# A change to a kernel

A Trainium2 kernel in raw Bass. Each change is traced through the code before it is run; then its result is given, and at the end why.

## The inputs

From the reference program:

~~~python
D_MODEL = 1024
BATCH = 1
SEQ = 1024
DEPTH = 1
HEAD_DIM = 64
N_Q_HEADS = 8
N_KV_HEADS = 2
GQ = N_Q_HEADS // N_KV_HEADS
WINDOW = 128
BLOCK = 128
ROPE_THETA = 10000.0
D_A = N_Q_HEADS * HEAD_DIM
D_KV = N_KV_HEADS * HEAD_DIM
CHUNK = 128
N_GROUPS = 4
D_B = D_MODEL // 2
GROUP_W = D_B // N_GROUPS
EPS = 1e-6
NEG = -1e30
SPLIT_SIZES = [D_A, D_KV, D_KV, D_A,
               D_B, D_B, D_B,
               2 * D_MODEL]
SPLIT_IDX = [int(s) for s in np.cumsum(SPLIT_SIZES)[:-1]]
D_IN = int(sum(SPLIT_SIZES))
DEPTH_2 = 2
PLE_DIM = 256
N_MIXERS = 2
GLA_HEADS = 4
GLA_KEY_DIM = D_MODEL // 2
GLA_VAL_DIM = D_MODEL
GLA_DK = GLA_KEY_DIM // GLA_HEADS
GLA_DV = GLA_VAL_DIM // GLA_HEADS
GLA_GATE_RANK = 16
GLA_GATE_NORMALIZER = 16.0
GLA_CHUNK = 64
GLA_IN = 2 * GLA_KEY_DIM + 2 * GLA_VAL_DIM + GLA_GATE_RANK
FOX_HEADS = 16
FOX_WIDTH = D_MODEL
FOX_HD = FOX_WIDTH // FOX_HEADS
FOX_BLOCK = 128
FOX_IN = 4 * FOX_WIDTH + FOX_HEADS
N_GLA = (DEPTH_2 + 1) // 2
def setup_inputs(seed=0):
    out = dict(first_inputs(seed))
    for name, value in second_inputs(seed + 1).items():
        if name != "x":
            out[name + "_2"] = value
    return out
def setup_inputs(seed=0):
    import zlib
    import numpy as np
    out = dict(_drawn_inputs(seed))
    spreads = {}
    factors = {'g_post': 2.891,
     'sinks': 8.0,
     'ln_v_g': 7.106,
     'ln_v_b': 8.0,
     'norm_mixer_2': 2.978,
     'gla_b_a_2': 2.836,
     'gla_o_norm_2': 6.101,
     'fox_q_norm_2': 8.0,
     'fox_k_norm_2': 8.0,
     'ple_norm_2': 8.0,
     'final_norm_2': 2.728}
    for name, (base, spread) in spreads.items():
        noise = np.random.default_rng([zlib.crc32(name.encode()), seed]).standard_normal(out[name].shape)
        drawn = base * np.exp(spread * noise) if base else spread * noise
        out[name] = __import__('jax').numpy.asarray(drawn.astype(out[name].dtype))
    for name, factor in factors.items():
        out[name] = (out[name] * factor).astype(out[name].dtype)
    return out
~~~

## The kernel

This version passes the check below. Parts that the changes do not touch are left out, as marked.

~~~python
from contextlib import ExitStack
import numpy as np
import concourse.bass as bass
from concourse import mybir
F32 = mybir.dt.float32
F32R = mybir.dt.float32r
I32 = mybir.dt.int32
ALU = mybir.AluOpType
ACT = mybir.ActivationFunctionType
AX = mybir.AxisListType
P = 128
D = 1024
S = 1024
KC = D // P
NB = S // P
HALF = 512
EPS = 1e-6
NEG = -1e30
SWA_HEADS, SWA_KV, HD = 8, 2, 64
# ... lines 20 to 22 left out
FOX_HEADS = 16
T_Q, T_K, T_V, T_G, T_VB, T_ZA, T_U, T_ZB = 0, 4, 5, 6, 22, 26, 30, 34
T_PJ, T_WO, T_LR, T_GLA, T_GO, T_PLE0 = 38, 46, 54, 55, 79, 87
T_F, T_FOX, T_FO, T_PLE1, N_TILES = 95, 96, 128, 136, 144
# ... lines 27 to 29 left out
U_F, U_FOX, U_FO, U_PLE1, N_UNITS = 115, 116, 148, 156, 172
# ... lines 31 to 36 left out
_at = 0
for _name, _n in _COLS:
    COL[_name] = (_at, _n)
    _at += _n
# ... lines 41 to 47 stand in the diff
    ctx = ExitStack()
    base = (nc.sbuf_base + 31) // 32 * 32
    KB = 1024
    def sb(name, shape, at, dt=F32):
        return nc.alloc_sbuf_tensor_at(name, shape, dt, offset=base + int(at * KB))
# ... lines 53 to 104 left out
    NM = sb("NM", [P, 2, 4], 204.0625)
    DEN = sb("DEN", [P, 2, 4], 204.125)
# ... lines 107 to 130 left out
    fox_c = nc.dram_tensor("fox_c", [FOX_HEADS, S], F32).ap()
    psG = ctx.enter_context(nc.psum_tensor("psG", [P, 4, HALF], F32))
    psA = ctx.enter_context(nc.psum_tensor("psA", [P, 4, HALF], F32))
    def unit(b):
        return psG[:, 2 * b:2 * b + 2, :].rearrange("p a f -> p (a f)")
    def pair(b):
        return psA[:, 2 * b:2 * b + 2, :].rearrange("p a f -> p (a f)")
    def mat(name):
        return MATS[:, MAT[name], :]
# ... lines 140 to 147 left out
    w_split = sem("w_split")
    tile_begun = sem("tile_begun")
    psum_full = sem("psum_full")
    a_free = sem("a_free")
    psum_free = sem("psum_free")
# ... lines 153 to 228 left out
    def sp_inputs(sp):
        sp.dma_start(COLS[:, :], cols).then_inc(consts_loaded, 16)
        sp.dma_start(MATS[:, :, :], mats).then_inc(consts_loaded, 16)
        sp.dma_start(SINK[:, :], rows[:, 0:8].to_broadcast([P, 8])).then_inc(consts_loaded, 16)
        sp.dma_start(POSI[:, :], pos.to_broadcast([P, S])).then_inc(pos_loaded, 16)
# ... lines 234 to 237 left out
    def sp_stream(sp):
        def load(t, i, first=False):
            if not first:
                sp.wait_ge(w_split, t - 1)
# ... lines 242 to 247 left out
    def pool_stream(pool):
        def cut(t, turn, i, first=False):
            pool.wait_ge(raw_loaded[i % RAW_SLOTS], turn * 32 + 16 * (i // RAW_SLOTS + 1))
            if not first:
                pool.wait_ge(tile_begun, t - 2)
            pool.sem_inc(wait_held, 1)
            nc.gpsimd.tensor_scalar(WH[:, i, :], RAW[:, i % RAW_SLOTS, :], 1.0, 0.0, ALU.mult, ALU.add).then_inc(w_high, 1)
            pool.wait_ge(w_high, t + 1)
            nc.gpsimd.tensor_tensor(WL[:, i, :], RAW[:, i % RAW_SLOTS, :], WH[:, i, :].bitcast(F32), ALU.subtract).then_inc(w_split, 1)
# ... lines 257 to 265 left out
    class Begin:
        def __init__(self, n):
            self.n = n
        def mark(self, ins):
            if self.n:
                ins.then_inc(tile_begun, 1)
                self.n -= 1
    def gemm(pe, t, u, slot, b, halves=(0, 1), kw=range(KC), ka=range(KC), begun=1, fill=None, free=True, release=False):
        if 0 in halves:
            pe.wait_ge(w_split, t + 1)
            if free:
                pe.wait_ge(psum_free, u - 1)
        mark = Begin(begun)
        def part(h, w, a, first, last):
            ws = slice(w * P, (w + 1) * P)
            xs = slice(h * HALF, (h + 1) * HALF)
            f, l = three(psG[:, 2 * b + h, :], WH[:, slot, ws], WL[:, slot, ws], AH[:, a, xs], AL[:, a, xs], first, last)
            mark.mark(f)
            return l
        kk = list(zip(kw, ka))
        if fill is None and not release:
            for h in halves:
                for n, (w, a) in enumerate(kk):
                    l = part(h, w, a, n == 0, n == len(kk) - 1)
        else:
            for n, (w, a) in enumerate(kk):
                if fill is not None:
                    pe.wait_ge(a_ready, KC * fill + a + 1)
                for h in halves:
                    l = part(h, w, a, n == 0, n == len(kk) - 1)
                if release and n < KC - 1:
                    l.then_inc(a_free, 1)
        if 1 in halves:
            l.then_inc(psum_full, 1)
    def gemm_slices(pe, t, u, slot, b, fill=None, begins=0, free=True):
        mark = Begin(1)
        order = [(h, c) for h in range(2) for c in range(KC)] if fill is None else [(h, c) for c in range(KC) for h in range(2)]
        def cut(h, c):
            if (h, c) == order[0]:
                pe.wait_ge(w_split, t + 1)
                if free:
                    pe.wait_ge(psum_free, u - 1)
            if fill is not None and h == 0:
                pe.wait_ge(a_ready, KC * fill + c + 1)
            ws, xs = slice(c * P, (c + 1) * P), slice(h * HALF, (h + 1) * HALF)
            f, l = three(psG[:, 2 * b + h, :], WH[:, slot, ws], WL[:, slot, ws], AH[:, c, xs], AL[:, c, xs], c == 0, c == KC - 1)
            if order.index((h, c)) >= begins:
                mark.mark(f)
            if (h, c) == order[-1]:
                l.then_inc(psum_full, 1)
# ... lines 316 to 318 left out
    def side_by_side(first, second, fill, free=True):
# ... lines 320 to 329 left out
            l = nc.tensor.matmul(psA[:, 2, at + n:at + n + 1], src[:, n * P:(n + 1) * P], mat("ones")[:, 0:1], start=True, stop=True)
        return l
    LO, HI = slice(0, HALF), slice(HALF, S)
# ... lines 333 to 336 left out
            l = nc.tensor.matmul(psA[:, 2, at + n:at + n + 1], src[:, s:s + P], mat("ones")[:, 0:1], start=True, stop=True)
# ... lines 338 to 348 left out
            l = nc.tensor.transpose(psA[:, h, n * P:(n + 1) * P], RC[:, m:m + 1].to_broadcast([P, P]), mat("ident"))
        return l
    def half_cut(out, slot, c, cols):
        ws = slice(c * P, (c + 1) * P)
        return three(out, WH[:, slot, ws], WL[:, slot, ws], AH[:, c, cols], AL[:, c, cols], c == 0, c == KC - 1)
# ... lines 354 to 444 left out
            l = nc.tensor.transpose(psA[:, n // 4, (n % 4) * P:(n % 4 + 1) * P], RC[:, n:n + 1].to_broadcast([P, P]), mat("ident"))
# ... lines 446 to 462 left out
            l = nc.tensor.matmul(ada_out(i)[0][:, n:n + 1], ASUM[i][:, n * P:(n + 1) * P], mat("ones")[:, 0:1], start=True, stop=True)
# ... lines 464 to 480 left out
            l = nc.tensor.transpose(psA[:, n // 4, (n % 4) * P:(n % 4 + 1) * P], M2[:, n * P:(n + 1) * P], mat("ident"))
# ... lines 482 to 509 left out
                        l = nc.tensor.transpose(psA[:, 2 + hf, j * P:(j + 1) * P], PR[:, i % 2, j, hf * P:(hf + 1) * P], mat("ident"))
# ... lines 511 to 570 left out
        def tile(j, i, fill=None):
# ... lines 572 to 576 left out
    def pe_out(pe, t0, u0, fill, begun=0, release=False):
# ... lines 578 to 625 left out
    def act_swa(act):
        def cut(n, b):
            for r in range(2):
                hs = slice(64 * r, 64 * r + 64)
                nc.scalar.activation(QX[hs, b, r, :, :], Q[hs, :, bass.ds(n * P, P)], ACT.Copy)
            nc.scalar.activation(VSH[:, b, :, :], V[:, bass.ds(n, 2), :], ACT.Copy)
            for r in range(2):
                hs = slice(64 * r, 64 * r + 64)
                for half in range(2):
                    l = nc.scalar.activation(SKA[64 * half:64 * half + 64, b, r, :], K[hs, bass.ds(n * P, 2 * P)], ACT.Copy)
            l.then_inc(qs_high, 1)
        def body(it, first, last=False):
            for i in range(4):
# ... lines 639 to 646 left out
                for j in range(4):
                    nc.scalar.activation(PR[:, i % 2, j, :], psA[:, j // 2, (j % 2) * 256:(j % 2 + 1) * 256], ACT.Exp,
                                         bias=NM[:, i % 2, j:j + 1], accum_out=DEN[:, i % 2, j:j + 1])
# ... lines 650 to 895 left out
    def dve_swa(dve):
        def cut(n, b):
            dve.wait_ge(qs_high, n + 1)
            for r in range(2):
                hs, to = slice(64 * r, 64 * r + 64), slice(64 * (1 - r), 64 * (1 - r) + 64)
                nc.vector.tensor_tensor(QX[to, b, r, :, :], Q[hs, :, bass.ds(n * P, P)], QX[hs, b, r, :, :].bitcast(F32), ALU.subtract)
            nc.vector.tensor_tensor(VSL[:, b, :, :], V[:, bass.ds(n, 2), :], VSH[:, b, :, :].bitcast(F32), ALU.subtract)
            for r in range(2):
                hs = slice(64 * r, 64 * r + 64)
                l = nc.vector.tensor_tensor(SKB[hs, b, r, :], K[hs, bass.ds(n * P, 2 * P)], SKA[hs, b, r, :].bitcast(F32), ALU.subtract)
            l.then_inc(qs_ready, 1)
# ... lines 907 to 1029 left out
        def fill(j, cols, spread, base, tn, high, ready):
            def low(j):
                dve.wait_ge(high, base[1] + j + 1)
                nc.vector.tensor_tensor(AL[:, j, cols], TN[:, j % 2, cols], AH[:, j, cols].bitcast(F32), ALU.subtract).then_inc(ready, 1)
            if j < KC:
                if j >= 2:
                    dve.wait_ge(ready, base[1] + j - 1)
                nc.vector.scalar_tensor_tensor(TN[:, j % 2, cols], X[:, j, cols], col("norm0", j), spread, ALU.mult, ALU.mult).then_inc(tn, 1)
            if j:
                dve.wait_ge(tn, base[0] + j)
                low(j - 1)
# ... lines 1041 to 1139 left out
    alink = achain.link
# ... lines 1141 to 1172 left out
                l = nc.tensor.transpose(psA[:, 2 + g % 2, at:at + P], OT[:, b, d * P:(d + 1) * P], mat("ident"))
# ... lines 1174 to 1181 left out
            l = nc.tensor.matmul(psA[:, n // 4, (n % 4) * P:(n % 4 + 1) * P], LAH[:, n, :], mat("decay_sum"), start=True, stop=True)
# ... lines 1183 to 1191 left out
            l = nc.tensor.transpose(psA[:, 2 + n // 4, (n % 4) * P:(n % 4 + 1) * P], KF[:, n * P:(n + 1) * P], mat("ident"))
# ... lines 1193 to 1209 left out
        def fill(n):
            for _ in range(n):
                if queue:
                    queue.pop(0)()
# ... lines 1214 to 1523 left out
    def pe_ple_halves(pe, layer, t0, u0):
# ... lines 1525 to 1532 left out
        for i in range(KC):
            j, cols, b = step(i)
            full = half_full if i < 4 else psum_full
            if i < 4:
                pe.wait_ge(w_split, t0 + j + 1)
            free(i, 0)
            for c in range(KC):
                f, l = half_cut(psG[:, gate + b, :], (t0 + j) % 4, c, cols)
                if c == 0 and (i == 0 or i > 4):
                    f.then_inc(tile_begun, 1)
# ... lines 1543 to 1554 left out
    def pe_hi_sums(pe, k):
        pe.wait_ge(sq_used, sq_base(k + 1))
        pe_half_sums(RS, 1, 8)[1].then_inc(sum_full, 1)
# ... lines 1558 to 1560 left out
    def pe_ple(pe, layer, t0, u0, f, k):
        for j in range(WHOLE):
# ... lines 1563 to 1578 left out
            l.then_inc(psum_full, 1)
        pe_ple_halves(pe, layer, t0, u0)
    def act_ple(act, layer, u0, k, e):
# ... lines 1582 to 1585 left out
        for i in range(4):
            j, cols, b = step(i)
            act.wait_ge(half_free, 4 + 8 * layer + 2 * i + 1)
            nc.scalar.activation(SG[:, b, LO], SG[:, b, LO], ACT.Sigmoid).then_inc(lo_sg, 1)
# ... lines 1590 to 1594 left out
            nc.scalar.activation(SQ[:, b, LO], X[:, j, LO], ACT.Square).then_inc(lo_squares, 1)
        act.wait_ge(lo_sums, SUM_FROM + layer + 1)
        act_half_root(0, psA[:, 2, 0:4]).then_inc(lo_root, 1)
        def gate_hi(j):
            act.wait_ge(psum_free, u0 + 2 * j + 1)
            nc.scalar.activation(SG[:, j % 2, HI], SG[:, j % 2, HI], ACT.Sigmoid).then_inc(sg_ready, 1)
        def square_hi(j):
            act.wait_ge(x_upd, KC * e + j + 1)
            act.wait_ge(sq_used, sq_base(k) + j - 2)
            nc.scalar.activation(SQ[:, j % 2, HI], X[:, j, HI], ACT.Square).then_inc(sq_ready, 1)
        def fill(n):
            if layer == 0:
                act.wait_ge(lo_tn, FILL_FROM + n + 1)
                nc.scalar.activation(AH[:, n, LO], TN[:, n % 2, LO], ACT.Copy).then_inc(lo_high, 1)
# ... lines 1609 to 1628 left out
        if layer == 0:
            for n in range(KC):
                act.wait_ge(tn_ready, KC * 2 + n + 1)
                nc.scalar.activation(AH[:, n, HI], TN[:, n % 2, HI], ACT.Copy).then_inc(a_high, 1)
    def dve_ple(dve, layer, u0, k, e):
        gate, prod = 2 * (u0 % 2), 2 * ((u0 + 1) % 2)
        lo, hi = psA[:, 0, :], psA[:, 1, :]
        def add_lo(i):
# ... lines 1637 to 1641 left out
            nc.vector.tensor_tensor(RS[:, LO], RS[:, LO], SQ[:, i % 2, LO], ALU.add).then_inc(lo_added, 1)
        def add_hi(j):
            dve.wait_ge(sq_ready, KC * k + j + 1)
            dve.wait_ge(sq_used, sq_base(k) + j - 1)
            nc.vector.tensor_tensor(RS[:, HI], RS[:, HI], SQ[:, j % 2, HI], ALU.add).then_inc(sq_used, 1)
        def gate_lo(i):
            j, cols, b = step(i)
# ... lines 1649 to 1653 left out
            nc.vector.tensor_tensor(SG[:, b, LO], psG[:, gate + b, :], RSB[:, LO], ALU.mult).then_inc(half_free, 1)
        def prod_lo(i):
            j, cols, b = step(i)
            dve.wait_ge(lo_sg, 4 * layer + i + 1)
            dve.wait_ge(half_full, 4 + 8 * layer + 2 * i + 2)
            nc.vector.tensor_tensor(SG[:, b, LO], psG[:, prod + b, :], SG[:, b, LO], ALU.mult).then_inc(half_free, 1)
            dve.wait_ge(half_free, 4 + 8 * layer + 2 * i + 2)
            nc.vector.tensor_tensor(X[:, j, LO], X[:, j, LO], SG[:, b, LO], ALU.add).then_inc(lo_upd, 1)
        def gate_hi(j):
            dve.wait_ge(psum_full, u0 + 2 * j + 1)
            dve.wait_ge(x_upd, KC * e + j - 1)
            nc.vector.tensor_tensor(SG[:, j % 2, HI], psG[:, gate + j % 2, :], RSB[:, HI], ALU.mult).then_inc(psum_free, 1)
        def prod_hi(j):
            dve.wait_ge(sg_ready, KC * layer + j + 1)
            dve.wait_ge(psum_full, u0 + 2 * j + 2)
            nc.vector.tensor_tensor(SG[:, j % 2, HI], psG[:, prod + j % 2, :], SG[:, j % 2, HI], ALU.mult).then_inc(psum_free, 1)
            dve.wait_ge(psum_free, u0 + 2 * j + 2)
            nc.vector.tensor_tensor(X[:, j, HI], X[:, j, HI], SG[:, j % 2, HI], ALU.add).then_inc(x_upd, 1)
        def low(n, cols, high, ready, at):
            dve.wait_ge(high, at + n + 1)
            nc.vector.tensor_tensor(AL[:, n, cols], TN[:, n % 2, cols], AH[:, n, cols].bitcast(F32), ALU.subtract).then_inc(ready, 1)
        def first(n):
            if layer:
                if n < KC:
                    nc.vector.scalar_tensor_tensor(X[:, n, LO], X[:, n, LO], col("final", n), lo, ALU.mult, ALU.mult).then_inc(x_final, 1)
                return
            if n < KC:
                if n >= 2:
                    dve.wait_ge(lo_ready, FILL_FROM + n - 1)
                nc.vector.scalar_tensor_tensor(TN[:, n % 2, LO], X[:, n, LO], col("norm1", n), lo, ALU.mult, ALU.mult).then_inc(lo_tn, 1)
# ... lines 1684 to 1687 left out
        for j in range(WHOLE):
            dve.wait_ge(psum_full, u0 + 2 * j + 1)
# ... lines 1690 to 1693 left out
            dve.wait_ge(psum_full, u0 + 2 * j + 2)
# ... lines 1695 to 1734 left out
        if layer:
            for n in range(KC):
                nc.vector.scalar_tensor_tensor(X[:, n, HI], X[:, n, HI], col("final", n), hi, ALU.mult, ALU.mult).then_inc(x_final, 1)
            return
        for n in range(KC):
            if n >= 2:
                dve.wait_ge(a_ready, KC * 6 + n - 1)
            nc.vector.scalar_tensor_tensor(TN[:, n % 2, HI], X[:, n, HI], col("norm1", n), hi, ALU.mult, ALU.mult).then_inc(tn_ready, 1)
            if n:
                dve.wait_ge(tn_ready, KC * 2 + n)
                low(n - 1, HI, a_high, a_ready, KC * 6)
        dve.wait_ge(tn_ready, KC * 2 + KC)
        low(KC - 1, HI, a_high, a_ready, KC * 6)
    PAIRS = FOX_HEADS // 2
# ... lines 1749 to 1755 stand in the diff
    CB = sb("CB", [P, 2, S], 208)
    FDR = sb("FDR", [P, HALF], 212)
    JUNK = sb("JUNK", [P, 2, S], 216, mybir.dt.bfloat16)
    LF = sb("LF", [P, S], 216)
# ... lines 1760 to 1777 stand in the diff
    Q_AT, K_AT = [1, 2, 3, 5], [13, 14, 15, 21]
    assert Q_AT[0] > filled(16) and K_AT[0] > filled(32)
    f_min = sem("f_min")
    f_log = sem("f_log")
    f_ready = sem("f_ready")
    f_turned = sem("f_turned")
    f_high = sem("f_high")
    nct_ready = sem("nct_ready")
    fset_ready = sem("fset_ready")
    fsq_ready = sem("fsq_ready")
# ... lines 1788 to 1791 left out
    fn_done = sem("fn_done")
# ... lines 1793 to 1795 left out
    fdup_ready = sem("fdup_ready")
    fkb_ready = sem("fkb_ready")
    c_stored = sem("c_stored")
    cb_loaded = [sem(f"cb_loaded{r}") for r in range(2)]
    fv_turned = sem("fv_turned")
    fv_high = sem("fv_high")
    fv_ready = sem("fv_ready")
    fs_full = sem("fs_full")
    fmax_ready = sem("fmax_ready")
    fm_full = sem("fm_full")
    fm_ready = sem("fm_ready")
    ft_full = sem("ft_full")
    fexp_done = sem("fexp_done")
# ... lines 1809 to 1813 left out
    def fox_buf(x):
        return unit((U_FOX + x) % 2)
    def head_rows(r):
# ... lines 1817 to 1824 stand in the diff
        return r, h, n, lo, (h + 1) * HALF - lo
    N_KEPT, FOX_BEGUN = 2, 4
    N_FOX_CUT = KC - 1
# ... lines 1828 to 1832 left out
    def pe_fox_begun(pe, j):
        b = (U_FO + j) % 2
        def cut(c, h):
            if c == 0 and h == 0:
                pe.wait_ge(w_split, T_FO + j + 1)
                if j < N_KEPT:
                    pe.wait_ge(psum_free, U_FO + j - 1)
                else:
                    pe.wait_ge(kept_read, j - N_KEPT + 1)
            if j == 0 and h == 0:
                pe.wait_ge(a_ready, KC * 7 + c + 1)
            ws, xs = slice(c * P, (c + 1) * P), slice(h * HALF, (h + 1) * HALF)
            f, l = three(psG[:, 2 * b + h, :], WH[:, j, ws], WL[:, j, ws], AH[:, c, xs], AL[:, c, xs],
                         c == 0, j < N_KEPT and c == N_FOX_CUT - 1)
            if j == 0 and c == 0 and h == 0:
                f.then_inc(tile_begun, 1)
            if j < N_KEPT and c == N_FOX_CUT - 1 and h == 1:
                l.then_inc(kept_full, 1)
# ... lines 1851 to 1853 left out
    def pe_fox_out(pe):
        pe.wait_ge(a_ready, KC * 7 + KC)
        c = KC - 1
        for j in range(FOX_BEGUN):
            kept = j < N_KEPT
            for h in range(2):
# ... lines 1860 to 1862 left out
                if j == 1 and h == 0:
                    f.then_inc(tile_begun, 1)
            l.then_inc(psum_full, 1)
# ... lines 1866 to 1870 left out
    def fox_tile(p, x):
        return p * 4 + (T_FOX + x), p * 4 + (U_FOX + x), (T_FOX + x) % 4, (U_FOX + x) % 2
    def pe_fox_sums(pe, p, x):
        pe.wait_ge(fsq_ready, p * 2 + (x + 1))
        for n in range(NB):
            at = SUMS_AT + x * 2 * NB + 2 * n
            l = nc.tensor.matmul(psA[:, 0, at:at + 2], FSQ[x][:, n * P:(n + 1) * P], mat("head_ones")[:, 0:P:HD], start=True, stop=True)
        l.then_inc(fsum_full, 1)
    def pe_fox_spread(pe, p, x):
        pe.wait_ge(frec_ready, p * 3 + (x + 2))
        if x:
            pe.wait_ge(fn_done, p * 2 + 1)
# ... lines 1883 to 1886 left out
    def pe_fox_in(pe):
        lag, f_at, q_at = 2, 2 * (U_F % 2), 2 * (U_FOX % 2)
        for h, cols in enumerate((LO, HI)):
            for n in range(KC + lag):
                if n < KC:
                    if h == 0 and n == 0:
                        pe.wait_ge(w_split, T_F + 1)
# ... lines 1894 to 1897 left out
                    if h == 0 and n == 0:
                        f.then_inc(tile_begun, 1)
                    if h and n == KC - 1:
                        l.then_inc(psum_full, 1)
                if n >= lag:
                    if h == 0 and n == lag:
                        pe.wait_ge(w_split, T_FOX + 1)
                    if n == lag:
                        pe.wait_ge(psum_free, U_PLE0 + 14 + 2 * h)
                    f, l = half_cut(psG[:, q_at + h, :], T_FOX % 4, n - lag, cols)
                    if h and n == KC:
# ... lines 1909 to 1942 stand in the diff
        pe_fox_spread(pe, 0, 1)
        for cut in v[12:] + gate:
            cut()
        pe.wait_ge(nct_ready, 1)
        pe.wait_ge(fset_ready, 1)
    def pe_fox_pair(pe, p, more):
        nxt = p + 1
        if more:
            queue = [cut for x in range(3) for cut in gemm_slices(pe, *fox_tile(nxt, x))]
            last = list(gemm_slices(pe, *fox_tile(nxt, 3)))
# ... lines 1953 to 1955 left out
        fill_max, fill_sum = (FILL_MAX, FILL_SUM) if more else (FILL_MAX_LAST, FILL_SUM_LAST)
        def fill(n, of=queue):
            for _ in range(n):
                if of:
                    of.pop(0)()
        def score(i, r, b):
            n = (i + 1) * P
            for at in range(0, n, HALF):
                ks = slice(at, min(at + HALF, n))
                out = psA[:, 2 * b + at // HALF, 0:ks.stop - at]
                last = ks.stop == n
                l = nc.tensor.matmul(out, FX[:, r, i * P:n], FKA[:, r, ks], start=True, stop=not last)
                if last:
                    l = nc.tensor.matmul(psA[:, 2 * b + i // 4, (i % 4) * P:(i % 4 + 1) * P], IDR[:, :], FHIDE[:, :], start=False, stop=True)
# ... lines 1970 to 1986 stand in the diff
            ks, qs, out = slice(n * P, (n + 1) * P), slice(lo, lo + w), psA[:, j % 2, 0:w]
            nc.tensor.matmul(out, FKA[:, r, ks], FX[:, r, qs], start=True, stop=False)
            l = nc.tensor.matmul(out, FKB[:, r, ks], FX2[:, r, qs], start=False, stop=lo > n * P)
# ... lines 1990 to 1992 left out
        def weigh(j):
# ... lines 1994 to 1997 left out
            elif h and n == 0:
                pe.wait_ge(fo_read, p * 4 + (r + 1))
            vs = slice(HD * r, HD * r + P)
            out = psA[:, 2 + r, HALF - w:HALF]
            nc.tensor.matmul(out, FVH[:, n, vs], FTH[:, j % 2, 0:w], start=n == 0, stop=False)
            nc.tensor.matmul(out, FVL[:, n, vs], FTH[:, j % 2, 0:w], start=False, stop=False)
            pe.wait_ge(ft_ready, p * N_P + (j + 1))
            nc.tensor.matmul(out, FVH[:, n, vs], FTL[:, j % 2, 0:w], start=False, stop=j in ENDS).then_inc(fpv_done, 1)
        for i in range(NB):
            fill(fill_max[i])
# ... lines 2008 to 2034 stand in the diff
        turned(0)
        turned(1)
        for j in range(N_P):
# ... lines 2038 to 2057 left out
        while queue:
            fill(1)
    def pe_fox(pe):
        pe_fox_in(pe)
# ... lines 2062 to 2071 stand in the diff
        to, f = (FSQ[x][:, :], ACT.Square) if n < 2 else (FN[x], ACT.Copy)
        hs = slice((n % 2) * HALF, (n % 2 + 1) * HALF)
        l = nc.scalar.activation(to[:, hs], fox_buf(x)[:, hs], f)
        if n == 1:
            l.then_inc(fsq_ready, 1)
        elif n == 3:
            l.then_inc(psum_free, 1)
    def act_fox_root(act, p):
        act.wait_ge(fsum_full, p * 2 + 2)
        nc.scalar.activation(FREC[:, :, :].rearrange("p x n -> p (x n)"), psA[:, 0, SUMS_AT:HALF], ACT.Sqrt, bias=col("eps64")).then_inc(froot_ready, 1)
    def act_fox_qk(act, p):
        act.wait_ge(fn_done, p * 2 + 1)
        for r in range(2):
            nc.scalar.activation(FX[head_rows(r), r, :], FN[0][head_rows(r), :], ACT.Copy, scale=-1.0).then_inc(fqk_high, 1)
        act.wait_ge(fqk_high, p * 2 + 2)
        for r in range(2):
            act.dma_start(FX2[head_rows(r), r, :].bitcast(F32), FX[head_rows(r), r, :].bitcast(F32)).then_inc(fx2_loaded, 16)
        act.wait_ge(fn_done, p * 2 + 2)
        for r in range(2):
            nc.scalar.activation(FKA[head_rows(r), r, :], FN[1][head_rows(r), :], ACT.Copy, scale=8.0)
            nc.scalar.activation(FKA[other_rows(r), r, :], FN[1][head_rows(r), :], ACT.Copy, scale=8.0).then_inc(fdup_ready, 1)
    def act_fox_c(act, p, r):
        act.dma_start(CB[:, r, :], fox_c.rearrange("(p r) s -> p (r s)", r=2)[bass.ds(p, 1), r * S:(r + 1) * S].to_broadcast([P, S])).then_inc(cb_loaded[r], 16)
    def act_fox_v(act, p):
        act.wait_ge(psum_full, p * 4 + (U_FOX + 3))
        nc.scalar.activation(VF[:, :], fox_buf(2), ACT.Copy).then_inc(psum_free, 1)
# ... lines 2098 to 2100 left out
    def act_fox_gates(act):
        act.wait_ge(parked, 32)
        fs = slice(0, FOX_HEADS)
        act.wait_ge(f_min, 1)
        nc.scalar.activation(EXF[fs, :], unit(U_F % 2)[fs, :], ACT.Abs, bias=col("b_f")[fs, :]).then_inc(psum_free, 1)
        act.wait_ge(psum_free, U_F + 1)
        alink(nc.scalar.activation(EXF[fs, :], EXF[fs, :], ACT.Exp, scale=-1.0))
# ... lines 2108 to 2122 stand in the diff
        act_fox_qk(act, 0)
        act_fox_v(act, 0)
    def act_fox_pair(act, p, more):
# ... lines 2126 to 2136 stand in the diff
            if j >= 2:
                act.wait_ge(fpv_done, p * N_P + (j - 1))
            nc.scalar.activation(FTH[:, j % 2, 0:w], psA[:, j % 2, 0:w], ACT.Copy).then_inc(ft_high, 1)
        if not more:
            act.wait_ge(fqk_ready, 2 * PAIRS)
        act.wait_ge(psum_full, u + 4)
        if not more:
            act_fill(act, 7, Y[:, 0, :], (fo_read, 4), 0)
            act_fill(act, 7, Y[:, 1, :], (fo_read, 8), 1)
        nc.scalar.activation(Y[:, bass.ds(p, 1), :].rearrange("p a f -> p (a f)"), fox_buf(3), ACT.Silu).then_inc(psum_free, 1)
        nc.scalar.activation(FSPARE[:, :], mat("ones")[:, 0:1], ACT.Exp)
# ... lines 2148 to 2165 stand in the diff
            if not more and j in KEPT_AT:
                act_fox_kept(act, KEPT_AT.index(j))
            if not more and j == ENDS[2] + 1:
# ... lines 2169 to 2171 left out
        if more:
            nc.scalar.activation(FSPARE[:, :], mat("ones")[:, 0:1], ACT.Sqrt)
# ... lines 2174 to 2188 left out
    def dve_fox_rex(dve, x):
        nc.vector.tensor_copy(FREX[x][:, :].rearrange("p (n f) -> p n f", f=HD), FREC[:, x, :].unsqueeze(2).to_broadcast([P, 2 * NB, HD])).then_inc(frec_ready, 1)
    def dve_fox_norm(dve, p, x):
        dve.wait_ge(fspread_full, p * 2 + (x + 1))
        dve.wait_ge(psum_free, p * 4 + (U_FOX + x + 1))
        nc.vector.scalar_tensor_tensor(FN[x], FN[x], col("k_gain" if x else "q_gain"), pair(0), ALU.mult, ALU.mult).then_inc(fn_done, 1)
    def dve_fox_q(dve, p):
        for r in range(2):
# ... lines 2197 to 2207 stand in the diff
        nc.vector.tensor_scalar(LF[fs, :], unit(U_F % 2)[fs, :], col("b_f")[fs, :], 0.0, ALU.add, ALU.min).then_inc(f_min, 1)
        dve.wait_ge(f_min, 1)
# ... lines 2210 to 2220 stand in the diff
        dve_fox_rex(dve, 0)
        dve_fox_rex(dve, 1)
        dve_fox_norm(dve, 0, 0)
# ... lines 2224 to 2228 left out
    def dve_fox_pair(dve, p, more):
        u, nxt = p * 4 + U_FOX, p + 1
        def peak(i, r):
            s = r * NB + i
            dve.wait_ge(fs_full, p * N_S + (s + 1))
            if i == 0:
                dve.wait_ge(cb_loaded[r], p * 16 + 16)
            if s >= 2:
# ... lines 2237 to 2243 stand in the diff
            dve.wait_ge(ft_high, p * N_P + (j + 1))
            nc.vector.tensor_tensor(FTL[:, j % 2, 0:w], psA[:, j % 2, 0:w], FTH[:, j % 2, 0:w].bitcast(F32), ALU.subtract).then_inc(ft_ready, 1)
        def divide(r, h, step):
            e = 2 * h + r
            hs, ds = head_rows(r), other_rows(r)
            if step == 0:
                dve.wait_ge(fpv_done, p * N_P + (ENDS[e] + 1))
            if step < 4:
                cs = slice(step * P, (step + 1) * P)
                l = nc.vector.reciprocal(FDR[hs, cs], psA[ds, 2 + r, cs])
# ... lines 2254 to 2256 left out
            y = Y[hs, bass.ds(p, 1), h * HALF:(h + 1) * HALF].rearrange("p a f -> p (a f)")
            dve.wait_ge(psum_free, u + 4)
            dve.wait_ge(fdr_ready, p * 8 + (2 * e + 1))
# ... lines 2260 to 2274 stand in the diff
        l.then_inc(fv_ready, 1)
        for i in range(NB):
# ... lines 2277 to 2282 stand in the diff
                divide(*step)
        divide(1, 1, 0)
        if more:
# ... lines 2286 to 2297 left out
    def dve_fox(dve):
        dve.wait_ge(parked, 32)
        dve_fox_gates(dve)
        dve.wait_ge(nct_ready, 1)
# ... lines 2302 to 2304 left out
    def sp_out(sp):
        for h, cols in enumerate((LO, HI)):
            for j in range(KC):
                sp.wait_ge(x_final, KC * h + j + 1)
                sp.dma_start(outT[j][:, cols], X[:, j, cols]).then_inc(out_stored, 16)
# ... lines 2310 to 2398 left out
    return np.stack([_tile(t) for t in tiles])
def _columns(x):
# ... lines 2401 to 2414 left out
    put("eps", np.full(P, EPS))
    put("eps64", np.full(P, HD * EPS))
    put("half_pi", np.full(P, np.pi / 2))
    return out
def _matrices():
    r, c = np.arange(P)[:, None], np.arange(P)[None, :]
    m = {
        "ident": r == c,
        "ones": np.ones((P, P)),
        "head_ones": r // HD == c // HD,
        "hide_all": np.full((P, P), NEG),
# ... lines 2426 to 2432 stand in the diff
    return np.stack([np.asarray(m[n], np.float32) for n in MAT], 1)
def kernel(**inputs):
    import concourse.bacc as bacc
    from concourse.bass_utils import run_bass_kernel_spmd
    x = {k: np.asarray(v) for k, v in inputs.items()}
    rows = np.concatenate([x["sinks"].ravel(), x["ln_v_g"].ravel(), x["ln_v_b"].ravel(), x["b_s"].ravel(),
                           x["gla_b_a_2"].ravel()])[None]
    arrays = {
        "xT": x["x"][0].T.reshape(KC, P, S),
        "pT": x["p_2"][:, 0].transpose(0, 2, 1).reshape(2, 2, P, S),
        "pos": x["positions"].astype(np.int32),
# ... lines 2444 to 2459 left out
~~~

## The check

Each version is built for the chip and then run in the instruction-level simulator with its race detector on. The run must end, and the outputs must be finite and agree with the reference within bounds. A version can fail by a data race, a semaphore race, a deadlock, NaN or inf, wrong values, a read of memory that it has not written, or a refusal by the build. The simulator fills memory that was never written with NaN and refuses most reads of bytes that still belong to an earlier tile.

## Change 1, to the kernel above

~~~diff
--- before.py
+++ after.py
@@ -41,7 +41,7 @@
 N_COLS = _at
 ROW = {"sinks": (0, 8), "ln_g": (8, 512), "ln_b": (520, 512), "b_s": (1032, 512), "b_a": (1544, 512)}
 N_ROWS = 2056
-MAT = {n: i for i, n in enumerate(["ident", "ones", "head_ones", "decay_sum", "spare", "causal_sum",
+MAT = {n: i for i, n in enumerate(["ident", "ones", "head_ones", "decay_sum", "carry_sum", "causal_sum",
                                    "hide_all", "hide_prev", "hide_cur", "causal_w"])}
 N_MATS = len(MAT)
 def build(nc, xT, pT, pos, cols, rows, mats, w_ada, w_tiles, ws_t, w_a2, ple_w, outT):
@@ -1749,7 +1749,7 @@
     FX, FKA = sb("FX", [P, 2, S], 144, F32R), sb("FKA", [P, 2, S], 152, F32R)
     FKB, FX2 = sb("FKB", [P, 2, S], 160, F32R), sb("FX2", [P, 2, S], 168, F32R)
     FVH, FVL = sb("FVH", [P, NB, 3 * HD], 176, F32R), sb("FVL", [P, NB, 3 * HD], 182, F32R)
-    CF = sb("CF", [P, S], 160)
+    CF, CARRY = sb("CF", [P, P], 200), sb("CARRY", [P, 1], 200.5)
     FTH, FTL = sb("FTH", [P, 2, HALF], 192, F32R), sb("FTL", [P, 2, HALF], 204, F32R)
     EXF = sb("EXF", [P, S], 192)
     VF = sb("VF", [P, S], 200)
@@ -1760,18 +1760,18 @@
     FSQ = [sb("FSQ_Q", [P, S], 216), sb("FSQ_K", [P, S], 208)]
     FREX = [sb("FREX_Q", [P, S], 216), sb("FREX_K", [P, S], 188)]
     FN = [Y[:, KC - 1, :], sb("FN_K", [P, S], 196)[:, :]]
-    LFT, NCT = sb("LFT", [P, NB, FOX_HEADS], 220), sb("NCT", [P, NB, FOX_HEADS], 220.5)
+    LFT, NCT = sb("LFT", [P, FOX_HEADS, NB], 220), sb("NCT", [P, FOX_HEADS, NB], 220.5)
     FHIDE = sb("FHIDE", [P, P], 221, F32R)
     FREC = sb("FREC", [P, 2, 2 * NB], 221.5)
-    NMX, PB, FSPARE = sb("NMX", [P, 2 * NB], 221.625), sb("PB", [P, NB, 2], 221.6875), sb("FSPARE", [P, 1], 221.75)
+    NMX, PB, FSPARE = sb("NMX", [P, 2 * NB], 221.625), sb("PB", [P, 2, NB], 221.6875), sb("FSPARE", [P, 1], 221.75)
     N_S = 2 * NB
     PIECES = [(r, h, n) for h in range(2) for r in range(2) for n in range(4 * (h + 1))]
     N_P = len(PIECES)
     ENDS = [PIECES.index((r, h, 4 * h + 3)) for h in range(2) for r in range(2)]
     SUMS_AT = HALF - 4 * NB
-    FILL_MAX = [0, 1, 1, 1, 1, 1, 1, 1, 2, 0, 1, 2, 1, 1, 1, 1, 1, 1, 2]
-    FILL_SUM = [3, 1, 1, 1, 1, 1, 1, 2, 1, 1, 1, 1, 2, 1, 1, 1, 1, 1, 1, 1, 1, 1, 1, 1]
-    FILL_MAX_LAST = [0, 0, 0, 0, 0, 0, 1, 1, 2, 0, 1, 2, 2, 1, 1, 2, 2, 2, 2]
+    FILL_MAX = [0, 1, 1, 1, 1, 1, 1, 1, 1, 2, 1, 2, 1, 1, 1, 1, 1, 1, 2]
+    FILL_SUM = [2, 1, 1, 1, 1, 1, 1, 2, 1, 1, 1, 1, 2, 1, 1, 1, 1, 1, 1, 1, 1, 1, 1, 1]
+    FILL_MAX_LAST = [0, 0, 0, 0, 0, 0, 1, 1, 1, 1, 1, 2, 2, 1, 1, 2, 2, 2, 2]
     FILL_SUM_LAST = [3, 1, 1, 1, 1, 1, 1, 1, 1, 1, 1, 1, 1, 1, 1, 1, 1, 1, 1, 1, 1, 1, 1, 1]
     def filled(n):
         return int(np.argmax(np.cumsum(FILL_SUM) + sum(FILL_MAX) >= n))
@@ -1817,8 +1817,8 @@
         return slice(64 * r, 64 * r + 64)
     def other_rows(r):
         return head_rows(1 - r)
-    def max_row(r):
-        return slice(64 * (1 - r), 64 * (1 - r) + 1)
+    def max_rows(r):
+        return slice(64 * (1 - r), 64 * (1 - r) + NB)
     def piece(j):
         r, h, n = PIECES[j]
         lo = max(n * P, h * HALF)
@@ -1909,34 +1909,34 @@
                         f.then_inc(tile_begun, 1)
                     if h and n == KC + lag - 1:
                         l.then_inc(psum_full, 1)
-                if h == 0 and n == 3:
-                    pe_hi_sums(pe, 4)
-                elif h == 0 and n == 6:
+            if h == 0:
+                pe_hi_sums(pe, 4)
+                pe.wait_ge(w_split, T_FOX + 2)
+            for c in range(KC):
+                f, l = half_cut(psA[:, 3 - h, :], (T_FOX + 1) % 4, c, cols)
+                if h == 0 and c == 3:
                     pe_hi_spread(pe, 4)
-        gemm(pe, *fox_tile(0, 1))
+                elif h and c == 0:
+                    f.then_inc(tile_begun, 1)
+        l.then_inc(psum_full, 1)
         pe.wait_ge(f_ready, 1)
         for n in range(NB):
             l = nc.tensor.transpose(psA[:, 0, n * FOX_HEADS:(n + 1) * FOX_HEADS], LF[0:FOX_HEADS, n * P:(n + 1) * P],
                                     mat("ident")[0:FOX_HEADS, 0:FOX_HEADS])
         l.then_inc(f_turned, 1)
         pe.wait_ge(f_ready, 2)
-        for n in range(NB):
-            for m in range(n + 1):
-                l = nc.tensor.matmul(psA[0:FOX_HEADS, 2 + n // 4, (n % 4) * P:(n % 4 + 1) * P], LFT[:, m, :],
-                                     mat("causal_sum" if m == n else "ones"), start=(m == 0), stop=(m == n))
-        l.then_inc(f_turned, 1)
+        nc.tensor.matmul(psA[:, 1, 0:P], LFT[:, :, :].rearrange("p h n -> p (h n)"), mat("causal_sum"), start=True, stop=True).then_inc(f_turned, 1)
         v, gate = list(gemm_slices(pe, *fox_tile(0, 2))), list(gemm_slices(pe, *fox_tile(0, 3)))
         pe_fox_sums(pe, 0, 0)
-        for cut in v[:4]:
-            cut()
-        pe_fox_sums(pe, 0, 1)
-        for cut in v[4:6]:
+        for cut in v[:3]:
             cut()
         pe.wait_ge(f_high, 1)
-        for n in range(NB):
-            l = nc.tensor.transpose(psA[:, 2, n * FOX_HEADS:(n + 1) * FOX_HEADS], CF[0:FOX_HEADS, n * P:(n + 1) * P],
-                                    mat("ident")[0:FOX_HEADS, 0:FOX_HEADS])
-        l.then_inc(f_turned, 1)
+        nc.tensor.matmul(psA[:, 1, P:P + 1], mat("carry_sum"), CF[:, P - 1:P], start=True, stop=True).then_inc(f_turned, 1)
+        pe_fox_sums(pe, 0, 1)
+        for cut in v[3:6]:
+            cut()
+        pe.wait_ge(f_high, 2)
+        nc.tensor.transpose(psA[:, 2, 0:P], CF[:, :], mat("ident")).then_inc(f_turned, 1)
         pe_fox_spread(pe, 0, 0)
         for cut in v[6:12]:
             cut()
@@ -1970,17 +1970,14 @@
             l.then_inc(fs_full, 1)
         def row(r):
             pe.wait_ge(fmax_ready, p * N_S + NB * (r + 1))
-            for n in range(NB):
-                l = nc.tensor.transpose(psA[:, 2 + n // 4, (n % 4) * P:(n % 4 + 1) * P],
-                                        NMX[:, r * NB + n:r * NB + n + 1].to_broadcast([P, P]), mat("ident"))
-            l.then_inc(fm_full, 1)
+            nc.tensor.transpose(psA[0:NB, 3, HALF - P:HALF], NMX[:, r * NB:(r + 1) * NB], mat("ident")).then_inc(fm_full, 1)
         def turned(j):
             r, h, n, lo, w = piece(j)
             if j >= 2:
                 pe.wait_ge(ft_ready, p * N_P + (j - 1))
             if j == 0:
                 pe.wait_ge(fm_ready, p * 2 + 1)
-                pe.wait_ge(fkb_ready, p * 2 + 2)
+                pe.wait_ge(fkb_ready, p * 4 + 4)
                 pe.wait_ge(fx2_loaded, p * 32 + 32)
             elif PIECES[j] == (1, 0, 0):
                 pe.wait_ge(fm_ready, p * 2 + 2)
@@ -2008,27 +2005,28 @@
             if i == 0:
                 pe.wait_ge(fqk_ready, p * 2 + 1)
                 pe.wait_ge(fdup_ready, p * 2 + 1)
-            elif i == 1:
-                pe.wait_ge(fn_done, p * 2 + 2)
-            else:
+            elif i >= 2:
                 pe.wait_ge(fmax_ready, p * N_S + (i - 1))
-            score(i, 0, (i + 1) % 2)
+            score(i, 0, i % 2)
         fill(fill_max[NB])
-        row(0)
+        pe.wait_ge(fmax_ready, p * N_S + (NB - 1))
         pe.wait_ge(psum_free, p * 4 + (U_FOX + 3))
         for n in range(NB):
             l = nc.tensor.transpose(psA[:, n // 4, (n % 4) * P:(n % 4 + 1) * P], VF[:, n * P:(n + 1) * P], mat("ident"))
         l.then_inc(fv_turned, 1)
+        fill(fill_max[NB + 1])
+        row(0)
         for i in range(NB):
             fill(fill_max[NB + 2 + i])
             if i == 0:
                 pe.wait_ge(fqk_ready, p * 2 + 2)
                 pe.wait_ge(fdup_ready, p * 2 + 2)
-                pe.wait_ge(fm_ready, p * 2 + 1)
             elif i == 1:
                 pe.wait_ge(fv_ready, p + 1)
             else:
                 pe.wait_ge(fmax_ready, p * N_S + (NB + i - 1))
+            if i == 4:
+                pe.wait_ge(fm_ready, p * 2 + 1)
             score(i, 1, (i + 1) % 2)
         fill(fill_max[2 * NB + 2])
         row(1)
@@ -2062,10 +2060,6 @@
         with pe.Fori(0, PAIRS - 1) as p:
             pe_fox_pair(pe, p, True)
         pe_fox_pair(pe, PAIRS - 1, False)
-    def act_fox_raw(act, p, x):
-        act.wait_ge(psum_full, p * 4 + (U_FOX + x + 1))
-        nc.scalar.activation(FSQ[x][:, :], fox_buf(x), ACT.Square).then_inc(fsq_ready, 1)
-        nc.scalar.activation(FN[x], fox_buf(x), ACT.Copy).then_inc(psum_free, 1)
     def act_fox_raw_part(act, p, x, n):
         if n == 0:
             act.wait_ge(psum_full, p * 4 + (U_FOX + x + 1))
@@ -2108,15 +2102,26 @@
         nc.scalar.activation(EXF[fs, :], EXF[fs, :], ACT.Ln, bias=mat("ones")[fs, 0:1]).then_inc(f_log, 1)
         nc.scalar.activation(FHIDE[:, :], HIDE[:, 2, :].bitcast(F32), ACT.Copy, scale=-1.0)
         act.wait_ge(f_turned, 1)
-        act_fox_raw(act, 0, 0)
-        act_fox_raw(act, 0, 1)
+        act.wait_ge(psum_full, U_FOX + 1)
+        nc.scalar.activation(FSQ[0][:, :], fox_buf(0), ACT.Square).then_inc(fsq_ready, 1)
+        nc.scalar.activation(FN[0], fox_buf(0), ACT.Copy).then_inc(psum_free, 1)
         act.wait_ge(f_turned, 2)
-        nc.scalar.activation(CF[fs, :], pair(1)[fs, :], ACT.Copy).then_inc(f_high, 1)
-        act.wait_ge(f_high, 1)
-        act.dma_start(fox_c, CF[fs, :]).then_inc(c_stored, 16)
+        nc.scalar.activation(CF[:, :], psA[:, 1, 0:P], ACT.Copy).then_inc(f_high, 1)
+        act.wait_ge(psum_full, U_FOX + 2)
+        for h, cols in enumerate((LO, HI)):
+            l = nc.scalar.activation(FSQ[1][:, cols], psA[:, 3 - h, :], ACT.Square)
+        l.then_inc(fsq_ready, 1)
+        for h, cols in enumerate((LO, HI)):
+            l = nc.scalar.activation(FN[1][:, cols], psA[:, 3 - h, :], ACT.Copy)
+        l.then_inc(psum_free, 1)
+        act.wait_ge(f_turned, 3)
+        alink(nc.scalar.activation(CARRY[:, :], psA[:, 1, P:P + 1], ACT.Copy))
+        nc.scalar.activation(CF[:, :], CF[:, :], ACT.Identity, bias=CARRY[:, :]).then_inc(f_high, 1)
+        act.wait_ge(f_high, 2)
+        act.dma_start(fox_c.rearrange("h (n t) -> (h n) t", t=P), CF[:, :]).then_inc(c_stored, 16)
         act_fox_root(act, 0)
-        act.wait_ge(f_turned, 3)
-        nc.scalar.activation(NCT[:, :, :].rearrange("p n h -> p (n h)"), psA[:, 2, 0:NB * FOX_HEADS], ACT.Copy, scale=-1.0).then_inc(nct_ready, 1)
+        act.wait_ge(f_turned, 4)
+        nc.scalar.activation(NCT[:, :, :].rearrange("p h n -> p (h n)"), psA[:, 2, 0:NB * FOX_HEADS], ACT.Copy, scale=-1.0).then_inc(nct_ready, 1)
         act.wait_ge(c_stored, 16)
         for r in range(2):
             act_fox_c(act, 0, r)
@@ -2126,11 +2131,13 @@
         u, nxt = p * 4 + U_FOX, p + 1
         def row(r):
             act.wait_ge(fm_full, p * 2 + (r + 1))
-            nc.scalar.activation(FX2[max_row(r), r, :], pair(1)[max_row(r), :], ACT.Copy).then_inc(fm_ready, 1)
+            for n in range(NB):
+                l = nc.scalar.activation(FX2[max_rows(r), r, n * P:(n + 1) * P], psA[0:NB, 3, HALF - P:HALF], ACT.Copy, scale=mat("ident")[0:NB, n:n + 1])
+            l.then_inc(fm_ready, 1)
         def exp(j):
             r, h, n, lo, w = piece(j)
             act.wait_ge(ft_full, p * N_P + (j + 1))
-            nc.scalar.activation(psA[:, j % 2, 0:w], psA[:, j % 2, 0:w], ACT.Exp, bias=PB[:, n, r:r + 1], scale=-1.0).then_inc(fexp_done, 1)
+            nc.scalar.activation(psA[:, j % 2, 0:w], psA[:, j % 2, 0:w], ACT.Exp, bias=PB[:, r, n:n + 1], scale=-1.0).then_inc(fexp_done, 1)
         def high(j):
             r, h, n, lo, w = piece(j)
             act.wait_ge(fexp_done, p * N_P + (j + 1))
@@ -2148,18 +2155,19 @@
         if not more:
             act_fill(act, 7, Y[:, 2, :], (fo_read, 12), 2)
             act_fill(act, 7, Y[:, 3, :], (fo_read, 16), 3)
-        row(0)
         act.wait_ge(fv_turned, p + 1)
         for r in range(2):
-            l = nc.scalar.activation(FVH[:, :, 2 * HD * r:2 * HD * r + HD], pair(0).rearrange("p (n f) -> p n f", f=P)[:, :, HD * r:HD * r + HD], ACT.Copy)
-        l.then_inc(fv_high, 1)
+            nc.scalar.activation(FVH[:, :, 2 * HD * r:2 * HD * r + HD], pair(0).rearrange("p (n f) -> p n f", f=P)[:, :, HD * r:HD * r + HD],
+                                 ACT.Copy).then_inc(fv_high, 1)
+        row(0)
         if not more:
             for j in range(4, N_FOX_CUT):
                 act_fill(act, 7, Y[:, j, :], (fo_read, 4 * (j + 1)), j)
-        row(1)
         for j in range(N_P):
             exp(j)
             high(j)
+            if j == 1:
+                row(1)
             for x, at in enumerate((Q_AT, K_AT)):
                 if more and j in at:
                     act_fox_raw_part(act, nxt, x, at.index(j))
@@ -2197,11 +2205,11 @@
             dve.wait_ge(fqk_high, p * 2 + (r + 1))
             nc.vector.scalar_tensor_tensor(FX[other_rows(r), r, :], FN[0][head_rows(r), :], -1.0, FX[head_rows(r), r, :].bitcast(F32),
                                            ALU.mult, ALU.subtract).then_inc(fqk_ready, 1)
-    def dve_fox_k(dve, p):
-        for r in range(2):
-            dve.wait_ge(fdup_ready, p * 2 + (r + 1))
-            nc.vector.scalar_tensor_tensor(FKB[head_rows(r), r, :], FN[1][head_rows(r), :], 8.0, FKA[head_rows(r), r, :].bitcast(F32),
-                                           ALU.mult, ALU.subtract).then_inc(fkb_ready, 1)
+    def dve_fox_k(dve, p, r, h):
+        cols = HI if h else LO
+        dve.wait_ge(fdup_ready, p * 2 + (r + 1))
+        nc.vector.scalar_tensor_tensor(FKB[head_rows(r), r, cols], FN[1][head_rows(r), cols], 8.0, FKA[head_rows(r), r, cols].bitcast(F32),
+                                       ALU.mult, ALU.subtract).then_inc(fkb_ready, 1)
     def dve_fox_gates(dve):
         fs = slice(0, FOX_HEADS)
         dve.wait_ge(psum_full, U_F + 1)
@@ -2210,11 +2218,11 @@
         dve.wait_ge(f_log, 1)
         nc.vector.tensor_tensor(LF[fs, :], LF[fs, :], EXF[fs, :], ALU.subtract).then_inc(f_ready, 1)
         dve.wait_ge(f_turned, 1)
-        nc.vector.tensor_copy(LFT[:, :, :].rearrange("p n h -> p (n h)"), psA[:, 0, 0:NB * FOX_HEADS]).then_inc(f_ready, 1)
+        nc.vector.tensor_copy(LFT[:, :, :], psA[:, 0, 0:NB * FOX_HEADS].rearrange("p (n h) -> p h n", n=NB)).then_inc(f_ready, 1)
         for r in range(2):
             nc.vector.memset(FX2[other_rows(r), r, :].bitcast(F32), 0.0)
             link(nc.vector.memset(FKB[other_rows(r), r, :].bitcast(F32), 0.0))
-            nc.vector.memset(FKB[max_row(r), r, :].bitcast(F32), -1.0)
+            nc.vector.memset(FKB[max_rows(r), r, :].bitcast(F32), -1.0)
         nc.vector.memset(FVH[:, :, HD:2 * HD].bitcast(F32), 1.0)
         nc.vector.memset(FVL[:, :, HD:2 * HD].bitcast(F32), 0.0).then_inc(fset_ready, 1)
         dve_fox_rec(dve, 0)
@@ -2237,7 +2245,7 @@
                 dve.wait_ge(fmax_ready, p * N_S + (s - 1))
             dve.sem_inc(wait_held, 1)
             n = (i + 1) * P
-            nc.vector.tensor_tensor_reduce(out=JUNK[:, s % 2, 0:n], in0=pair((i + 1) % 2)[:, 0:n], in1=CB[:, r, 0:n], scale=1.0, scalar=3e38,
+            nc.vector.tensor_tensor_reduce(out=JUNK[:, s % 2, 0:n], in0=pair((i + r) % 2)[:, 0:n], in1=CB[:, r, 0:n], scale=1.0, scalar=3e38,
                                            op0=ALU.add, op1=ALU.min, accum_out=NMX[:, s:s + 1]).then_inc(fmax_ready, 1)
         def low(j):
             r, h, n, lo, w = piece(j)
@@ -2260,15 +2268,16 @@
             nc.vector.tensor_tensor(FDR[hs, :], FDR[hs, :], y, ALU.mult).then_inc(fdr_ready, 1)
             dve.wait_ge(fdr_ready, p * 8 + (2 * e + 2))
             nc.vector.tensor_tensor(y, psA[hs, 2 + r, :], FDR[hs, :], ALU.mult).then_inc(fo_read, 1)
-        nc.vector.tensor_copy(PB[:, :, :], NCT[:, :, bass.ds(p * 2, 2)])
+        nc.vector.tensor_copy(PB[:, :, :], NCT[:, bass.ds(p * 2, 2), :])
         for i in range(NB):
             peak(i, 0)
+            if i in (1, 2):
+                dve_fox_k(dve, p, 0, i - 1)
             if not more and i in (4, 5, 6):
                 c = i - 4
                 dve_low(7, c, Y[:, c, :])
-        dve_fox_k(dve, p)
-        dve.wait_ge(fv_high, p + 1)
         for r in range(2):
+            dve.wait_ge(fv_high, p * 2 + (r + 1))
             vs = slice(2 * HD * r, 2 * HD * r + HD)
             l = nc.vector.tensor_tensor(FVL[:, :, vs], pair(0).rearrange("p (n f) -> p n f", f=P)[:, :, HD * r:HD * r + HD],
                                         FVH[:, :, vs].bitcast(F32), ALU.subtract)
@@ -2277,6 +2286,8 @@
             if not more and i < 4:
                 dve_low(7, 3 + i, Y[:, 3 + i, :])
             peak(i, 1)
+            if i in (0, 2):
+                dve_fox_k(dve, p, 1, i // 2)
         for j in range(N_P):
             low(j)
             for step in DIVIDE.get(j, ()):
@@ -2426,7 +2437,7 @@
         "hide_prev": np.where(c > r, 0.0, NEG),
         "hide_cur": np.where(c <= r, 0.0, NEG),
         "decay_sum": np.where(r <= c, 1.0 / GLA_NORMALIZER, 0.0),
-        "spare": np.zeros((P, P)),
+        "carry_sum": (r // NB == c // NB) & (r % NB < c % NB),
         "causal_sum": r <= c,
         "causal_w": r <= c,
     }
~~~

### Trace

1. Hunks in order.
   - MAT: slot 4 is renamed `carry_sum`.
   - CF moves from 160 KiB `[P,S]` to 200 KiB `[P,P]`, with CARRY at 200.5.
   - LFT, NCT and PB become head-major; the FILL lists change.
   - `max_rows(r)` covers 8 partitions.
   - `pe_fox_in`: K tile into psA banks 3 and 2, `pe_hi_sums` later, prefix sum as one matmul plus a carry.
   - `row`: one transpose into psA[0:8, 3, 384:512].
   - Score banks, VF transposes and waits are reordered; `fkb_ready` counts 4 per pair.
   - ACT: K read from psA, CARRY, 8-block `row`, `fv_high` 2 per pair, `row(1)` after j == 1.
   - DVE: `dve_fox_k` split by r and half, FVL waits per r. `_matrices` gets `carry_sum`.

2. Arithmetic of the prefix sum. LFT column is h*8+n, so `lhsT.T @ causal_sum` gives, on partition h*8+n, the running sum inside block n. `(r // NB == c // NB) & (r % NB < c % NB)` as lhsT adds column 127 of the earlier blocks of the same head. The Identity with `bias=CARRY` adds it. The transpose gives [t, h*8+n], which matches NCT `[P, h, n]`, and `PB[:, r, n:n+1]` matches the new copy. The DRAM view `"h (n t) -> (h n) t"` is a plain regrouping.

3. Do CF and CARRY collide with VF (200 to 204 KiB)? `act_fox_v(act, 0)` follows `act.wait_ge(c_stored, 16)` and `act.wait_ge(f_turned, 4)` on ACT, so the store and the transpose have both read CF. CARRY is written under `alink`, and the Identity signals `f_high` 2 before ACT proceeds. CF is overwritten in place only after `f_turned` 3, which the carry matmul raises. Closed.

4. K tile counts. `tile_begun` and `psum_full` each get one increment, as `gemm` gave. Tile 97 sits in slot 1; its cut needs `tile_begun` 95, met before F (95) begins. V (98) needs 96, given by F's mark; gate (99) needs 97, given by Q's mark at h=1, n=8, after F's last product. Tile 100 reuses slot 0 and needs 98: K's mark comes at h=1, c=0, after Q's loop. The unit numbers: V waits `psum_free` 117 (Q copied), gate waits 118 (K copied). Counts hold.

5. K banks. h=0 writes bank 3, h=1 bank 2. Bank 2 holds the half sums; h=1 follows `pe_hi_spread`, whose transposes take RC, formed from the root read out of bank 2. Later `transpose(psA[:, 2, 0:P], CF)` waits `f_high` 2, issued on ACT after both reads of banks 2 and 3. Bank 1 takes the causal product after every HI cut, hence after DVE finished with `hi`. Sums at bank 0 columns 480 on follow the LFT copy (`f_ready` 2).

6. Does moving `pe_hi_sums` to after all LO cuts of F and Q close a cycle? It now comes after all eight LO slices have been waited for, instead of about four. If ACT or DVE held a late LO fill behind the HI root, PE would stall. The deciding order of `fill`, `first` and the root is left out. The printed start of `act_ple` and the separate HI loop at the end do not show such an order. This stays an open risk.

7. Startup cycle test. PE: `f_turned` 1, 2, sums 0, v[:3] (needs 117), wait `f_high` 1, carry, sums 1 (needs `fsq_ready` 2), v[3:6], wait `f_high` 2. ACT: Q copied (117), CF (`f_high` 1), K read (`psum_full` 118 already raised), `f_turned` 3, `f_high` 2, root on `fsum_full` 2, `f_turned` 4. Each wait is met by an earlier step of the other engine.

8. Score banks. r=0 uses `i % 2`, and `pair((i + r) % 2)` gives the same; r=1 gives `(i+1) % 2` on both sides. Score 0 now writes pair(0), last read by the K norm. `fdup_ready` p*2+1 comes after ACT's `fn_done` p*2+2, which closes the dropped wait. VF goes to pair(0) after `fmax_ready` 7, i.e. peak 6, its last reader; peak 7 reads pair(1).

9. Bank 3 for `row`. `row(0)` waits for peak 7. ACT then reads bank 3; r=1 scores 0 and 2 touch bank 2 only (n = 128, 384), and score 4 (n = 640) is the first in bank 3, after `fm_ready` p*2+1. `row(1)` follows peak 7 of r=1, with bank 3's last score 6 long read. ACT reads it after j=1; piece 4 is `(1, 0, 0)` and waits `fm_ready` p*2+2, before weigh of r=1 writes bank 3. ACT needs only pieces 0 and 1 first, so there is no cycle.

10. `row` values. In block n, row k gets NMX times ident[k, n], so only k = n is non-zero; eight rows of -1 in FKB give minus the peak. Every block writes all eight rows. Partitions 0:8 to 64:72 start at a quadrant boundary, and input and scale both start at 0. PSUM goes to SBUF, legal for ScalarE.

11. FKB. Four increments per pair match `p * 4 + 4`; the r=0 halves come at i=1, 2 and r=1 at i=0, 2, all before `low(0)`. `head_rows` are disjoint from `max_rows`, and the old CF overlap with FKB is gone.

12. FVH and FVL. DVE's r=0 subtraction may run while ACT copies r=1; both read pair(0), banks 0 and 1. Outputs are disjoint in columns, and PE's next write to pair(0) waits `fv_ready`. The Trainium skill's PSUM page says that a ScalarE read against a VectorE read of one bank and quadrant raises a collision on the chip. No bytes are written by either, so this is not an ordinary data race; whether the check counts two reads as a bank conflict is not settled by the code. This is a real suspicion left standing.

13. FILL sums. FILL_MAX totals 21 (20 before), and FILL_SUM starts at 2 instead of 3, so 23 again. `filled(16)` = 0 < 1; `filled(32)` = 8 < 13. Both asserts hold. FILL_MAX_LAST totals 19 as before; index 9 is now consumed. Cut 17 falls in r=1 at i=5 and needs the Silu's `psum_free`, which ACT gives before FVH.

14. Last pair. `dve_low` 0 to 2 need ACT fills that precede FVH; 3 is filled there too, and 4 to 6 follow `row(0)`, which needs only r=0 peaks. No cycle.

15. Weighing. Arithmetic, counts and byte ordering close. Two doubts remain: the read-read overlap of step 12 and the unseen LO/HI order of step 6. The riskiest new access is the K product in psA bank 2, closed by `pe_hi_spread` before h=1 and `f_high` 2 after. The forecast is a pass, with a bank conflict the likeliest failure.

Verdict before the run: it passes the check (chance of passing: 66 in 100).

### Result

The version failed with a data race.

~~~text
PsumBankConflict: PSUM bank conflict (core 0): DVE READ(psA) and the earlier Activation READ(psA) both use PSUM bank 4, partitions 0-31, and nothing orders them: the earlier instruction is Activation instruction #606 and engine DVE is only synchronized with Activation instructions through #605.
Prior Instruction I-10364 : ACT Activation out=[dt.float32r@FVH_162_set+128:[[1536, 128], [192, 8], [1, 64]]] in=[dt.float32@psA_set+64:[[2048, 128], [128, 8], [1, 64]], 0, 1, 0] func=ActivationFunctionType.Copy  update:S[fv_high]++1
Current Instruction I-12645 : DVE TensorTensor wait:S[fv_high]>=R[DVE_tmp_12602] out=[dt.float32r@FVL_163_set:[[1536, 128], [192, 8], [1, 64]]] in=[dt.float32@psA_set:[[2048, 128], [128, 8], [1, 64]], dt.float32@FVH_162_set:[[1536, 128], [192, 8], [1, 64]]] op=AluOpType.subtract 
~~~

## Trying a fix

Step 12 left this open. Bank 4 is `psA[:, 0]`, half of `pair(0)`. ACT #606 is the r = 1 FVH copy; DVE's r = 0 FVL subtraction is synchronized only through #605, the r = 0 copy. The change's per-r `fv_high` wait allows it; DVE must wait for both copies.

~~~diff
--- before.py
+++ after.py
@@ -2278,5 +2278,5 @@
                 dve_low(7, c, Y[:, c, :])
         for r in range(2):
-            dve.wait_ge(fv_high, p * 2 + (r + 1))
+            dve.wait_ge(fv_high, p * 2 + 2)
             vs = slice(2 * HD * r, 2 * HD * r + HD)
             l = nc.vector.tensor_tensor(FVL[:, :, vs], pair(0).rearrange("p (n f) -> p n f", f=P)[:, :, HD * r:HD * r + HD],
~~~

With `fv_high` at p * 2 + 2, both ACT reads of `pair(0)` end before either FVL subtraction. ACT raises both counts after `fv_turned` alone, before `row(0)`, so no cycle is added, and two increments per pair still match. After that ACT reads bank 3 in `row(0)`, while DVE stays in banks 0 and 1, then bank 2. The remaining risk is a fault later in the pair, which the stop hid. Chance of passing: 84 in 100.

The patched version passed the check.

The pass confirms that ordering both FVL subtractions behind both FVH copies cures the conflict; on a chip it was not run. It gives up the overlap of DVE's first subtraction with ACT's r = 1 copy, which the per-r wait allowed, and leaves the second wait redundant. The forecast's "after `fv_turned` alone" is false: ACT's `act.wait_ge(psum_full, u + 4)` stands earlier in its program, and fills in the last pair. That no cycle is added still holds, since no wait stands between the two FVH copies on ACT.

## Why change 1 failed

The Trainium skill's PSUM page counts two engines' simultaneous reads of one bank and quadrant as a conflict, even at disjoint columns. Before the change, one increment on the later FVH copy and one wait, `fv_high, p + 1`, ordered both copies before both subtractions. On a chip, the page reports, such reads raise `PSUM_COLLISION` and mostly return wrong data when they overlap; this kernel's own overlap was not run there.

The trace in hindsight. Step 12 found the exact pair and cited the rule, then left it open: "whether the check counts two reads as a bank conflict is not settled by the code". The printed description of the check does not name PSUM bank conflicts; the result files one under data races. The cited page includes reads against reads, so the printed `p * 2 + (r + 1)` beside the per-r increment already showed two engines in one bank with no order. Step 15 named a bank conflict as the likeliest failure but still forecast a pass, and called the K product in bank 2 the riskiest new access.

Step 6's open stall did not occur: the patched version keeps that order and passed. The totals of step 13 hold.

To carry over. When a change splits one semaphore increment into one per slice so that a second engine starts sooner, check that the PSUM slices the first engine still accesses lie in banks or quadrants that the second does not touch: two engines' accesses to one PSUM bank and quadrant need an order, and ScalarE and VectorE reads need it even when neither writes a byte there.
